# A change to a kernel

A Trainium2 kernel in Tile. Each change is traced through the code before it is run; then its result is given, and at the end why.

## The inputs

From the reference program:

~~~python
D_MODEL = 2048
BATCH = 1
SEQ = 256
DEPTH = 1
D_MIX = D_MODEL
W_ATTN = D_MIX // 4
W_CONV = D_MIX // 4
W_HGRN = D_MIX // 4
W_RET = D_MIX - W_ATTN - W_CONV - W_HGRN
HEAD_DIM = 64
N_ATTN_HEADS = W_ATTN // HEAD_DIM
N_KV_HEADS = 2
WINDOW = 128
ATTN_BLOCK = 128
CONV_WIDTH = 3
HGRN_HEADS = 4
HGRN_DK = W_HGRN // HGRN_HEADS
HGRN_DV = W_HGRN // HGRN_HEADS
HGRN_CHUNK = 64
RET_HEADS = 4
RET_DK = W_RET // RET_HEADS
RET_DV = W_RET // RET_HEADS
RET_CHUNK = 128
N_EXPERTS = 16
N_GROUPS = 4
EXPERTS_PER_GROUP = N_EXPERTS // N_GROUPS
TOP_K = 2
D_EXPERT = 1024
DEEPNORM_ALPHA = (2.0 * DEPTH) ** 0.25
DEEPNORM_BETA = (8.0 * DEPTH) ** -0.25
LN_EPS = 1e-5
HEAD_NORM_EPS = 1e-6
D_IN_PROJ = sum(SPLIT_SIZES)
SPLIT_POINTS = tuple(sum(SPLIT_SIZES[:i + 1]) for i in range(len(SPLIT_SIZES) - 1))
kernel_name = "hybrid_parallel_groups_deepnorm_grouped_moe"
_drawn_inputs = setup_inputs
def setup_inputs(seed: int = 0) -> dict:
    key = jax.random.key(seed)
    ks = jax.random.split(key, 21)
    f32 = jnp.float32
    def nrm(k, shape, scale):
        return jax.random.normal(k, shape, f32) * scale
    gamma0 = 1.0 - 2.0 ** (-5.0 - np.arange(RET_HEADS, dtype=np.float32))
    ret_logit0 = jnp.asarray(np.log(gamma0) - np.log1p(-gamma0), dtype=f32)
    return {
        "x": nrm(ks[0], (BATCH, SEQ, D_MODEL), 1.0),
        "emb_ln_g": 1.0 + nrm(ks[1], (D_MODEL,), 0.02),
        "emb_ln_b": nrm(ks[2], (D_MODEL,), 0.02),
        "w_in": nrm(ks[3], (DEPTH, D_MODEL, D_IN_PROJ), D_MODEL ** -0.5),
        "attn_sink": nrm(ks[4], (DEPTH, N_ATTN_HEADS), 0.5),
        "conv_w": nrm(ks[5], (DEPTH, CONV_WIDTH, W_CONV), CONV_WIDTH ** -0.5),
        "hgrn_lb": nrm(ks[6], (DEPTH, HGRN_HEADS * HGRN_DK), 1.0),
        "hgrn_norm_g": 1.0 + nrm(ks[7], (DEPTH, W_HGRN), 0.02),
        "ret_decay_logit": ret_logit0[None, None, :] + nrm(ks[8], (DEPTH, 2, RET_HEADS), 0.01),
        "ret_norm_g": 1.0 + nrm(ks[9], (DEPTH, W_RET), 0.02),
        "w_out": nrm(ks[10], (DEPTH, D_MIX, D_MODEL), D_MIX ** -0.5 * DEEPNORM_BETA),
        "ln1_g": 1.0 + nrm(ks[11], (DEPTH, D_MODEL), 0.02),
        "ln1_b": nrm(ks[12], (DEPTH, D_MODEL), 0.02),
        "router_w": nrm(ks[13], (D_MODEL, N_EXPERTS), D_MODEL ** -0.5),
        "router_b": nrm(ks[14], (N_EXPERTS,), 0.01),
        "w_gate": nrm(ks[15], (DEPTH, N_EXPERTS, D_MODEL, D_EXPERT), D_MODEL ** -0.5),
        "w_up": nrm(ks[16], (DEPTH, N_EXPERTS, D_MODEL, D_EXPERT), D_MODEL ** -0.5),
        "w_down": nrm(ks[17], (DEPTH, N_EXPERTS, D_EXPERT, D_MODEL), D_EXPERT ** -0.5 * DEEPNORM_BETA),
        "ln2_g": 1.0 + nrm(ks[18], (DEPTH, D_MODEL), 0.02),
        "ln2_b": nrm(ks[19], (DEPTH, D_MODEL), 0.02),
    }
def setup_inputs(seed=0):
    import zlib
    import numpy as np
    out = dict(_drawn_inputs(seed))
    spreads = {}
    factors = {'attn_sink': 92.786,
     'hgrn_norm_g': 23.752,
     'ret_norm_g': 30.106,
     'ln2_g': 22.852,
     'ln2_b': 23.417,
     'router_b': 4.002}
    for name, (base, spread) in spreads.items():
        noise = np.random.default_rng([zlib.crc32(name.encode()), seed]).standard_normal(out[name].shape)
        drawn = base * np.exp(spread * noise) if base else spread * noise
        out[name] = __import__('jax').numpy.asarray(drawn.astype(out[name].dtype))
    for name, factor in factors.items():
        out[name] = (out[name] * factor).astype(out[name].dtype)
    return out
~~~

## The kernel

This version passes the check below. Parts that the changes do not touch are left out, as marked.

~~~python
import math
from contextlib import ExitStack
import concourse.bass as bass
import concourse.tile as tile
from concourse import mybir
from concourse._compat import with_exitstack
from concourse.masks import make_identity
F32 = mybir.dt.float32
F32R = mybir.dt.float32r
BF16 = mybir.dt.bfloat16
I8 = mybir.dt.int8
AF = mybir.ActivationFunctionType
ALU = mybir.AluOpType
AX = mybir.AxisListType
PSUM = bass.MemoryType.PSUM
P = 128
S = 256
D = 2048
KD = D // P
NT = S // P
HEADS = 4
A_HEADS = 8
NE = 16
NG = 4
EG = 4
FE = 1024
CAP = 64
OVF_AT = 4
N_RING_0 = 3
N_RING_A = 11
N_RING_B = 2
N_RING = N_RING_0 + N_RING_A + N_RING_B
WINDOW = 128
LN_EPS = 1e-5
HN_EPS = 1e-6
ALPHA = 2.0 ** 0.25
_SPLIT = dict(a_q=512, a_k=128, a_v=128, c_b=512, c_c=512, c_h=512, g_q=512, g_zf=512, g_zb=512,
              g_i=512, g_o=512, r_q=512, r_k=512, r_v=512, r_g=512)
COL = {}
# ... lines 40 to 43 left out
Y_ATTN, Y_CONV, Y_HGRN, Y_RET = 0, 4, 8, 12
WARM = (12, 12, 3, 3, 22)
AHEAD = (3, 6, 9, 11, 14, 16, 19, 21, 24, 27, 29)
GATHER = {0: ((0, 2), (2, 2)), 2: ((4, 4),), 4: ((8, 4),), 6: ((12, 4),)}
def view(ap, offset, dims):
    return bass.AP(tensor=ap.tensor, offset=ap.offset + offset,
                   ap=[list(ap.ap[0])] + [list(d) for d in dims])
@with_exitstack
def encoder_kernel(ctx, tc, x, emb_ln_g, emb_ln_b, w_in, attn_sink, conv_w, hgrn_lb, hgrn_norm_g,
# ... lines 53 to 55 left out
    V, A, G, T = nc.vector, nc.scalar, nc.gpsimd, nc.tensor
    const = ctx.enter_context(tc.tile_pool(name="const", bufs=1, side="left"))
    stat = ctx.enter_context(tc.tile_pool(name="stat", bufs=4, side="left"))
    acc_pool = ctx.enter_context(tc.tile_pool(name="ps_acc", bufs=4, space=PSUM))
    mix_ps = ctx.enter_context(tc.tile_pool(name="ps_mix", bufs=4, space=PSUM))
    def bank(name):
        return mix_ps.tile([P, 512], F32, name=name, tag="mix")
    def abank(name):
        return acc_pool.tile([P, 512], F32, name=name, tag="acc")
    w_cm = tc.tile_pool(name="wstage", bufs=1, side="left")
    wp = w_cm.__enter__()
    y_cm = tc.tile_pool(name="ypool", bufs=1, side="left")
    yp = y_cm.__enter__()
    ring_0 = ctx.enter_context(tc.tile_pool(name="ring_0", bufs=1, side="right",
                                             reuse_waits="tile"))
    m_cm = tc.tile_pool(name="mixing", bufs=1, side="right")
# ... lines 72 to 79 left out
    def wtile(name):
        if n_ring[0] == N_RING and spare:
            return spare.pop(0)
        i = n_ring[0] % N_RING
        n_ring[0] += 1
        for pool, n in rings:
            if i < n:
                return pool.tile([P, 2048], F32, name=name, tag="w", bufs=n)
            i -= n
    def load_gate_up(e, k0, wi):
        wt = wtile(f"w{wi}_{e}_{k0}").rearrange("p (k f) -> p k f", k=2)
        nc.sync.dma_start(wt, (w_gate, w_up)[wi][0, e, k0 * P:(k0 + 2) * P, :]
                          .rearrange("(k p) f -> p k f", p=P))
        return wt
    def fetch(n):
        for _ in range(n):
            i = len(fetched)
            fetched.append(load_gate_up(0, i // 2 * 2, i % 2))
    x_sb = const.tile([P, NT, D], F32, name="x_sb")
# ... lines 99 to 102 left out
    ident = const.tile([P, P], F32, name="ident")
    make_identity(nc, ident)
    half = const.tile([P, 2 * HEADS], F32, name="half")
    G.memset(half[:], -0.5)
    rows_e = mp.tile([32, P], F32, name="rows_e")
    for i, src in enumerate((emb_ln_g, emb_ln_b)):
        A.dma_start(rows_e[16 * i:16 * i + 16, :], src.rearrange("(k p) -> k p", p=P))
    def wdma(src, k0, c0, n, name):
        raw = wp.tile([P, 2, 512], F32, name=f"raw_{name}", tag="raw", bufs=4)
        nc.sync.dma_start(raw[:, :, :n], src[k0 * P:(k0 + 2) * P, c0:c0 + n]
                          .rearrange("(k p) c -> p k c", p=P))
        return raw
    raws = [wdma(w_in[0], k0, COL["g_zf"], 512, f"g_zf{k0}") for k0 in range(0, 8, 2)]
    NROW = 16 * 4 + 12 + 4 * 3
    rows = const.tile([NROW, P], F32, name="rows")
# ... lines 118 to 123 left out
    dl_bc = const.tile([P, 8], F32, name="dl_bc")
    nc.sync.dma_start(dl_bc[:], ret_decay_logit.rearrange("o a h -> o (a h)").broadcast_to([P, 8]))
    sink_bc = const.tile([P, A_HEADS], F32, name="sink_bc")
    nc.sync.dma_start(sink_bc[:], attn_sink.broadcast_to([P, A_HEADS]))
    rb_bc = const.tile([P, NE], F32, name="rb_bc")
    nc.sync.dma_start(rb_bc[:], router_b.rearrange("(o e) -> o e", o=1).broadcast_to([P, NE]))
    rw_sb = const.tile([P, KD, NE], F32, name="rw_sb")
    nc.sync.dma_start(rw_sb[:], router_w.rearrange("(k p) e -> p k e", p=P))
    def blk(name):
        return mp.tile([P, 1024], F32, name=name, tag="blk", bufs=10)
    def rstd_of(dst, var, eps):
        n = var.shape[-1]
        G.tensor_scalar(dst, var, float(eps), None, op0=ALU.add)
        G.tensor_tensor(out=dst, in0=dst, in1=half[:, :n], op=ALU.pow)
    def affine(i, dst, src, scale, shift):
        if i % 2:
            A.activation(dst, src, AF.Identity, bias=shift, scale=scale)
        else:
            V.tensor_scalar(dst, src, scale, shift, op0=ALU.mult, op1=ALU.add)
    masks = const.tile([P, 7, P], I8, name="masks")
    slot = const.tile([P, CAP], F32, name="slot")
    tri = const.tile([P, P], BF16, name="tri")
    ones_bf = const.tile([P, P], BF16, name="ones_bf")
    ones = const.tile([P, P], F32, name="ones")
    lower = const.tile([P, 4, 4], I8, name="lower")
    cols = const.tile([P, NROW], F32, name="cols")
    lbs = const.tile([P, 4, 4], F32, name="lbs")
    lg = const.tile([P, 8], F32, name="lg")
    dabs = mp.tile([P, 384], F32, name="dabs")
    rpos = mp.tile([P, 384], F32, name="rpos")
    rneg = mp.tile([P, 384], F32, name="rneg")
    def col(base, k):
        return cols[:, base + k:base + k + 1]
    zmask = mp.tile([P, P], I8, name="zmask")
    def level_masks(levels):
        for i in levels:
            m = 1 << i
            mk = masks[:, i, :].rearrange("p (n m) -> p n m", m=m)
            G.affine_select(out=mk, in_=zmask.rearrange("p (n m) -> p n m", m=m),
                            pattern=[[-m, P // m], [0, m]], compare_op=ALU.is_ge, fill=1.0,
                            base=0, channel_multiplier=1)
            G.affine_select(out=mk, in_=mk, pattern=[[m, P // m], [0, m]], compare_op=ALU.is_ge,
                            fill=1.0, base=m - 1, channel_multiplier=-1)
    def router_masks():
        G.iota(slot[:], pattern=[[1, CAP]], base=1, channel_multiplier=0,
               allow_small_or_imprecise_dtypes=True)
        G.memset(ones_bf[:], 1.0)
        G.affine_select(out=tri[:], in_=ones_bf[:], pattern=[[1, P]], compare_op=ALU.is_gt, fill=0.0,
                        base=0, channel_multiplier=-1)
        G.memset(ones[:], 1.0)
        G.affine_select(out=lower[:], in_=zmask[:, :16].rearrange("p (a b) -> p a b", a=4),
                        pattern=[[-1, 4], [1, 4]], compare_op=ALU.is_ge,
                        fill=1.0, base=0, channel_multiplier=0)
    def distances():
        rel = mp.tile([P, 384], F32, name="rel", tag="dec", bufs=2)
        G.iota(rel[:], pattern=[[1, 384]], base=-P, channel_multiplier=-1,
               allow_small_or_imprecise_dtypes=True)
        far = mp.tile([P, 384], F32, name="far", tag="dec", bufs=2)
        G.tensor_scalar(rpos[:], rel[:], 0.0, None, op0=ALU.max)
        G.tensor_scalar(rneg[:], rel[:], -1.0, 0.0, op0=ALU.mult, op1=ALU.max)
        G.tensor_add(dabs[:], rpos[:], rneg[:])
        G.tensor_scalar(far[:], dabs[:], float(WINDOW), 1e30, op0=ALU.is_gt, op1=ALU.mult)
        G.tensor_add(dabs[:], dabs[:], far[:])
    def keep_warm(n):
        pw = bank("pw")
        for _ in range(n):
            T.matmul(pw[:, :P], ident[:], ident[:], start=True, stop=True)
    start = tc.manual_schedule(engines={mybir.EngineType.DVE, mybir.EngineType.Activation})
    start.__enter__()
    cols_e = mp.tile([P, 32], F32, name="cols_e")
    hT_hi = mp.tile([P, KD, S], F32R, name="hT_hi")
    hT_lo = mp.tile([P, KD, S], F32R, name="hT_lo")
    st_e = stat.tile([P, NT, 4, 6], F32, name="st_e", bufs=1)
    mv_e = stat.tile([P, NT, 2], F32, name="mv_e", bufs=1)
    rs_e = stat.tile([P, NT], F32, name="rs_e", bufs=1)
    nmr_e = stat.tile([P, 1], F32, name="nmr_e", bufs=1)
    h32 = {}
    def x_part(t, c):
        return x_sb[:, t, c * 512:(c + 1) * 512]
    def x_stats(t, cs):
        for c in cs:
            V.bn_stats(out=st_e[:, t, c, :], in_=x_part(t, c))
    def x_mean(t):
        V.bn_aggr(out=mv_e[:, t, :], in_=st_e[:, t].rearrange("p a b -> p (a b)"))
        rstd_of(rs_e[:, t:t + 1], mv_e[:, t, 1:2], LN_EPS)
    def x_norm(t, c):
        sl = x_part(t, c)
        if t == 0:
            A.activation(sl, sl, AF.Identity, bias=nmr_e[:], scale=rs_e[:, 0:1])
        else:
            V.tensor_scalar(sl, sl, mv_e[:, 1, 0:1], rs_e[:, 1:2], op0=ALU.subtract, op1=ALU.mult)
    def x_turn(t, c):
        pt = bank(f"pt_x{t}_{c}")
        for j in range(4):
            k = c * 4 + j
            T.transpose(pt[:, j * P:(j + 1) * P], x_sb[:, t, k * P:(k + 1) * P], ident[:])
        h32[t, c] = pt, blk(f"h32_{t}_{c}")[:, :512].rearrange("p (j t) -> p j t", j=4)
    def x_affine(t, c, js, i):
        pt, h = h32[t, c]
        for j in js:
            k = c * 4 + j
            affine(i, h[:, j, :], pt[:, j * P:(j + 1) * P], cols_e[:, k:k + 1],
                   cols_e[:, 16 + k:17 + k])
    def x_hi(t, c, j0=0, n=4):
        k0 = c * 4 + j0
        A.copy(hT_hi[:, k0:k0 + n, t * P:(t + 1) * P], h32[t, c][1][:, j0:j0 + n, :])
    def x_lo(t, c, j0=0, n=4):
        k0 = c * 4 + j0
        (V if t else G).tensor_tensor(out=hT_lo[:, k0:k0 + n, t * P:(t + 1) * P],
                                      in0=h32[t, c][1][:, j0:j0 + n, :],
                                      in1=hT_hi[:, k0:k0 + n, t * P:(t + 1) * P].bitcast(F32),
                                      op=ALU.subtract)
    def w_hi(raw, n, name):
        his = [wp.tile([P, 512], F32R, name=f"hi_{name}_{kk}", tag="hi", bufs=4) for kk in range(2)]
        for kk in range(2):
            A.copy(his[kk][:, :n], raw[:, kk, :n])
        return his
    def w_lo(raw, his, n, name, kks=(0, 1)):
        los = []
        for kk in kks:
            lo = wp.tile([P, 512], F32R, name=f"lo_{name}_{kk}", tag="lo", bufs=4)
            V.tensor_sub(lo[:, :n], raw[:, kk, :n], his[kk][:, :n].bitcast(F32))
            los.append(lo)
        return los
# ... lines 248 to 258 left out
    V.scalar_tensor_tensor(out=nmr_e[:], in0=mv_e[:, 0, 0:1], scalar=-1.0, in1=rs_e[:, 0:1],
                           op0=ALU.mult, op1=ALU.mult)
# ... lines 261 to 267 left out
        def w_split(i):
            raw = raws.pop(0) if raws else wdma(w_in[0], 2 * i, COL["g_zf"], 512, f"g_zf{2 * i}")
            hi = w_hi(raw, 512, f"g_zf{2 * i}")
            return hi, w_lo(raw, hi, 512, f"g_zf{2 * i}")
# ... lines 272 to 324 left out
    def constants():
# ... lines 326 to 336 left out
        lt = mp.tile([P, 3, 8], F32, name="lt")
        V.scalar_tensor_tensor(out=lt[:, 0, :], in0=dl_bc[:], scalar=-1.0, in1=dl_bc[:], op0=ALU.mult,
                               op1=ALU.min)
# ... lines 340 to 350 left out
        V.scalar_tensor_tensor(out=lg[:], in0=lt[:, 2, :], scalar=-2.0, in1=lg[:], op0=ALU.mult,
                               op1=ALU.add)
        yield
    tasks = [constants()]
    def pump():
        while tasks:
            try:
                next(tasks[0])
                return
            except StopIteration:
                tasks.pop(0)
    def drain():
        while tasks:
            pump()
    def wload(src, k0, c0, n, name):
        raw = wdma(src, k0, c0, n, name)
        hi = w_hi(raw, n, name)
        return hi, w_lo(raw, hi, n, name)
    def project(name, ft, tf, chunks=None):
        c0 = COL[name]
# ... lines 371 to 393 left out
    y_hi = yp.tile([P, KD, S], F32R, name="y_hi")
    y_lo = yp.tile([P, KD, S], F32R, name="y_lo")
    def split_y(f, src32, n):
        A.copy(y_hi[:, f:f + n, :], src32)
        V.tensor_sub(y_lo[:, f:f + n, :], src32, y_hi[:, f:f + n, :].bitcast(F32))
    def to_y(name, src, f0, gcol):
        y32 = blk(f"y32_{name}").rearrange("p (f s) -> p f s", f=4)
        for fp in range(2):
# ... lines 402 to 415 left out
    def to_tokens(name, acct):
        o = blk(name).rearrange("p (t f) -> p t f", t=NT)
        for t in range(NT):
            A.copy(o[:, t, :], acct[t][:])
        return o
    def silu_gate(name, acct):
        o = blk(f"s_{name}").rearrange("p (t f) -> p t f", t=NT)
        for t in range(NT):
            A.activation(o[:, t, :], acct[t][:], AF.Sigmoid)
            V.tensor_mul(o[:, t, :], o[:, t, :], acct[t][:])
        return o
    QQ = mp.tile([P, 2, HEADS, S], F32, name="QQ", tag="big", bufs=1)
    KK = ring_0.tile([P, 2, HEADS, S], F32, name="KK", tag="w", bufs=N_RING_0)
    TT = []
    for d, name in ((0, "g_zf"), (1, "g_zb")):
        accs, _ = project(name, 4, 0, None if d else first_chunks())
# ... lines 432 to 443 left out
    accs, _ = project("g_q", 4, 0)
# ... lines 445 to 447 left out
        sl = slice(2 * i, 2 * i + 2)
# ... lines 449 to 469 left out
            def part(arr, j, side):
                return view(arr[:, j, 0, :], side * m, [[2 * m, n2], [1, m]])
            def tot(arr, side, n):
                return view(arr[:, 0, :], side * m, [[2 * m, n2], [0, n]])
# ... lines 474 to 508 left out
    def hgrn_out(gi, sgo):
        yh = blk("yh").rearrange("p (t f) -> p t f", t=NT)
        for b in range(NT):
# ... lines 512 to 517 left out
            ms = stat.tile([P, HEADS], F32, name=f"ms_h{b}", tag="ms")
            sq = mp.tile([P, 512], F32, name=f"sq_h{b}", tag="tmp", bufs=2)
# ... lines 520 to 536 left out
    _, acct = project("g_i", 0, 512)
    fetch(1)
    gi = to_tokens("gi", acct)
    _, acct = project("g_o", 0, 512)
    sgo = silu_gate("g_o", acct)
    tasks.append(hgrn_out(gi, sgo))
    def attention(aq, ak, av):
        def scores(g, b):
            sc = blk(f"sc{b}{g}").rearrange("p (h s) -> p h s", h=4)
            ps = [bank(f"ps{b}{g}{j}") for j in range(2)]
            for hp in range(2):
                for j in range(2):
                    T.matmul(ps[j][:, hp * S:(hp + 1) * S],
                             aq[64 * j:64 * j + 64, g * 2 + hp, b * P:(b + 1) * P],
                             ak[64 * j:64 * j + 64, g, :], start=True, stop=True)
            for hp in range(2):
                for j in range(2):
                    h = g * 4 + hp * 2 + j
                    V.scalar_tensor_tensor(out=sc[:, hp * 2 + j, :],
                                           in0=dabs[:, (1 - b) * P:(1 - b) * P + S],
                                           scalar=-8.0 * 2.0 ** (-(h + 1)),
                                           in1=ps[j][:, hp * S:(hp + 1) * S], op0=ALU.mult,
                                           op1=ALU.add)
            mx = stat.tile([P, 4], F32, name=f"mx{b}{g}", tag="mx")
# ... lines 561 to 563 left out
            es = stat.tile([P, 4], F32, name=f"es{b}{g}", tag="es")
# ... lines 565 to 567 left out
            den = stat.tile([P, 4], F32, name=f"den{b}{g}", tag="den")
            for hh in range(4):
                A.activation(sc[:, hh, :], sc[:, hh, :], AF.Exp, bias=mx[:, hh:hh + 1],
                             scale=0.125, accum_out=den[:, hh:hh + 1])
            V.tensor_add(den[:], den[:], es[:])
            V.reciprocal(den[:], den[:])
# ... lines 574 to 576 left out
        def transposed(g, b, sc, pT):
            for hp in range(2):
                pp = bank(f"pp{b}{g}{hp}")
                for hh in range(2):
                    for sb in range(NT):
                        T.transpose(pp[:, (hh * 2 + sb) * P:(hh * 2 + sb + 1) * P],
                                    sc[:, hp * 2 + hh, sb * P:(sb + 1) * P], ident[:])
                V.tensor_copy(pT[hp][:, :, :, b, :], pp.rearrange("p (h s t) -> p h s t", h=2, s=NT))
        def weighted(g, pT):
            po = bank(f"pa{g}")
            for hp in range(2):
                for j in range(2):
                    for sb in range(NT):
                        T.matmul(po[64 * j:64 * j + 64, hp * S:(hp + 1) * S],
                                 av[:, sb, g * 64:(g + 1) * 64],
                                 pT[hp][:, j, sb].rearrange("p b t -> p (b t)"),
                                 start=(sb == 0), stop=(sb == NT - 1))
            split_y(Y_ATTN + 2 * g, po.rearrange("p (f s) -> p f s", f=2), 2)
        held = []
        for g in range(2):
            pT = [blk(f"pT{g}{hp}").rearrange("p (h s b t) -> p h s b t", h=2, s=NT, b=NT)
                  for hp in range(2)]
            for b in range(NT):
# ... lines 600 to 602 left out
                if held:
                    held.pop(0)()
                    yield
                held.append(lambda g=g, b=b, sc=sc, pT=pT: transposed(g, b, sc, pT))
            held.append(lambda g=g, pT=pT: weighted(g, pT))
        yield
        yield
# ... lines 610 to 612 left out
    accs, _ = project("a_q", 4, 0)
    aq = blk("aq").rearrange("p (f s) -> p f s", f=4)
    for i in range(2):
        A.copy(aq[:, 2 * i:2 * i + 2, :].rearrange("p f s -> p (f s)"), accs[i][:])
    accs, _ = project("a_k", 2, 0)
    akv = blk("akv")
    ak = akv[:, :512].rearrange("p (g s) -> p g s", g=2)
    av = akv[:, 512:768].rearrange("p (t f) -> p t f", t=NT)
    vT = akv[:, 768:1024]
    A.copy(vT, accs[0][:, S:2 * S])
    for g in range(2):
        for hf in range(2):
            A.copy(ak[64 * hf:64 * hf + 64, g, :], accs[0][64 * g:64 * g + 64, :S])
    def value_rows():
        pt = bank("pt_v")
        for t in range(NT):
            T.transpose(pt[:, t * P:(t + 1) * P], vT[:, t * P:(t + 1) * P], ident[:])
        A.copy(akv[:, 512:768], pt[:, :S])
        yield
    tasks.append(value_rows())
    tasks.append(attention(aq, ak, av))
    for c in range(4):
        for par, op in ((emb_ln_g, ALU.mult), (emb_ln_b, ALU.add)):
            bc = mp.tile([P, 512], F32, name=f"bc{c}{op}", tag="tmp", bufs=2)
# ... lines 637 to 641 left out
    def ret_scores(rq, rk, Aret):
        for h in range(HEADS):
            dec = mp.tile([P, 384], F32, name=f"dec{h}", tag="dec", bufs=2)
# ... lines 645 to 648 left out
            V.tensor_add(dec[:, P:2 * P], dec[:, P:2 * P], ident[:])
            pr = bank(f"pr{h}")
            for b in range(NT):
                T.matmul(pr[:, b * S:(b + 1) * S], rk[:, h, b * P:(b + 1) * P], rq[:, h, :],
# ... lines 653 to 657 left out
    def ret_out(Aret, rv, srg):
        yr = blk("yr").rearrange("p (t f) -> p t f", t=NT)
        for b in range(NT):
            po = bank(f"pr_o{b}")
            for h in range(HEADS):
                o = po[:, h * P:(h + 1) * P]
# ... lines 664 to 666 left out
            st = stat.tile([P, HEADS, 6], F32, name=f"st_r{b}", tag="st")
            mv = stat.tile([P, HEADS, 2], F32, name=f"mv_r{b}", tag="mvh")
            for h in range(HEADS):
                V.bn_stats(out=st[:, h, :], in_=po[:, h * P:(h + 1) * P])
                V.bn_aggr(out=mv[:, h, :], in_=st[:, h, :])
            rs = stat.tile([P, HEADS], F32, name=f"rs_r{b}", tag="ms")
# ... lines 673 to 685 left out
    accs, _ = project("r_q", 4, 0)
    rq = blk("rq").rearrange("p (h s) -> p h s", h=HEADS)
    for i in range(2):
        A.copy(rq[:, 2 * i:2 * i + 2, :].rearrange("p h s -> p (h s)"), accs[i][:])
    accs, _ = project("r_k", 4, 0)
    rk = blk("rk").rearrange("p (h s) -> p h s", h=HEADS)
    for i in range(2):
        A.mul(rk[:, 2 * i:2 * i + 2, :].rearrange("p h s -> p (h s)"), accs[i][:], float(P) ** -0.5)
    Aret = mp.tile([P, HEADS, NT, S], F32, name="Aret", tag="big", bufs=1)
    tasks.append(ret_scores(rq, rk, Aret))
    _, acct = project("r_v", 0, 512)
    rv = to_tokens("rv", acct)
    _, acct = project("r_g", 0, 512)
    srg = silu_gate("r_g", acct)
    tasks.append(ret_out(Aret, rv, srg))
    fetch(1)
    grw = const.tile([P, KD, 2, NE], F32, name="grw")
    rsum = const.tile([P, 2, NE], F32, name="rsum")
    def router_sums():
# ... lines 705 to 708 left out
        ksum = stat.tile([P, 2, NE], F32, name="ksum", tag="ksum", bufs=1)
        V.reduce_sum(ksum[:], grw.rearrange("p k i e -> p i e k"), axis=AX.X)
        yield
        pl = bank("prs")
        T.matmul(pl[:, :2 * NE], ones[:], ksum.rearrange("p i e -> p (i e)"), start=True, stop=True)
        V.tensor_copy(rsum[:, 0, :], pl[:, :NE])
        V.tensor_add(rsum[:, 1, :], pl[:, NE:2 * NE], rb_bc[:])
        yield
    tasks.append(router_sums())
    accs, _ = project("c_c", 4, 0)
    cc = blk("cc").rearrange("p (f s) -> p f s", f=4)
    for i in range(2):
        A.copy(cc[:, 2 * i:2 * i + 2, :].rearrange("p f s -> p (f s)"), accs[i][:])
    accs, _ = project("c_h", 4, 0)
    for i in range(2):
        sl = cc[:, 2 * i:2 * i + 2, :].rearrange("p f s -> p (f s)")
        V.tensor_mul(sl, sl, accs[i][:])
    cv = blk("cv").rearrange("p (f s) -> p f s", f=4)
    def convolution():
        for f in range(4):
            w = [col(R_CW, 4 * j + f) for j in range(3)]
            V.tensor_scalar(cv[:, f, 0:1], cc[:, f, 0:1], w[1], None, op0=ALU.mult)
            V.tensor_scalar(cv[:, f, 1:S], cc[:, f, 0:S - 1], w[0], None, op0=ALU.mult)
            V.scalar_tensor_tensor(out=cv[:, f, 1:S], in0=cc[:, f, 1:S], scalar=w[1],
                                   in1=cv[:, f, 1:S], op0=ALU.mult, op1=ALU.add)
            V.scalar_tensor_tensor(out=cv[:, f, 0:S - 1], in0=cc[:, f, 1:S], scalar=w[2],
                                   in1=cv[:, f, 0:S - 1], op0=ALU.mult, op1=ALU.add)
            yield
    tasks.append(convolution())
    accs, _ = project("c_b", 4, 0)
    drain()
    for i in range(2):
        sl = cv[:, 2 * i:2 * i + 2, :].rearrange("p f s -> p (f s)")
# ... lines 742 to 744 left out
    ring_a = ctx.enter_context(tc.tile_pool(name="ring_a", bufs=1, side="right",
                                             reuse_waits="tile"))
    rings.append((ring_a, N_RING_A))
    pre_cm = tc.tile_pool(name="pre", bufs=1, side="right")
    pre = pre_cm.__enter__()
    st1 = const.tile([P, NT, 4, 6], F32, name="st1")
    rlog = const.tile([P, NT, NE], F32, name="rlog")
    strips = const.tile([P, NE], F32, name="strips")
    V.reduce_sum(strips[:], ident.rearrange("p (j e) -> p e j", j=4)[:, :NE, :], axis=AX.X)
    logT = []
    def router_part(n):
        preT = pre.tile([P, NT, 512], F32, name=f"preT{n}", tag="preT")
        for t in range(NT):
            pt = bank(f"ppt{n}{t}")
            for j in range(4):
                T.transpose(pt[:, j * P:(j + 1) * P],
                            x_sb[:, t, n * 512 + j * P:n * 512 + (j + 1) * P], ident[:])
            A.copy(preT[:, t, :], pt[:])
        yield
        if n == 0:
            logT.append(bank("plogT"))
        for j in range(4):
            T.matmul(logT[0][32 * j:32 * j + 32, :S],
# ... lines 768 to 770 left out
    warm = const.tile([P, 1], F32, name="warm")
    A.activation(warm[:], y_hi[:, Y_CONV, 0:1].bitcast(F32), AF.Exp, scale=0.0)
    korder = [8, 10, 12, 14, 0, 2, 4, 6]
    for n in range(4):
        acct = [abank(f"wo{n}_{t}") for t in range(NT)]
        for k0 in korder:
            hi, lo = wload(w_out[0], k0, n * 512, 512, f"o{n}_{k0}")
# ... lines 778 to 793 left out
        for t in range(NT):
            V.bn_stats(out=st1[:, t, n, :], in_=x_sb[:, t, n * 512:(n + 1) * 512])
        tasks.append(router_part(n))
    drain()
    logS = pre.tile([P, NT, 512], F32, name="logS", tag="preT")[:, 0, :S]
    V.tensor_copy(logS, logT[0][:, :S])
    pl = bank("plog")
    for t in range(NT):
        T.matmul(pl[:, t * NE:(t + 1) * NE], logS[:, t * P:(t + 1) * P], strips[:], start=True,
# ... lines 803 to 807 left out
    ring_b = ctx.enter_context(tc.tile_pool(name="ring_b", bufs=1, side="left", reuse_waits="tile"))
    rings.append((ring_b, N_RING_B))
    mo = ctx.enter_context(tc.tile_pool(name="moe", bufs=2, side="left", reuse_waits="tile"))
    mv1 = const.tile([P, NT, 2], F32, name="mv1")
    for t in range(NT):
        V.bn_aggr(out=mv1[:, t, :], in_=st1[:, t].rearrange("p a b -> p (a b)"))
    rs1 = const.tile([P, NT], F32, name="rs1")
    rstd_of(rs1[:], mv1[:, :, 1], LN_EPS)
    nmr1 = const.tile([P, NT], F32, name="nmr1")
    V.scalar_tensor_tensor(out=nmr1[:], in0=mv1[:, :, 0], scalar=-1.0, in1=rs1[:], op0=ALU.mult,
                           op1=ALU.mult)
    def bc_last(ap2, n):
        return ap2.rearrange("p (a o) -> p a o", o=1).to_broadcast([P, ap2.shape[-1], n])
    rt = const.tile([P, 4, NT], F32, name="rt")
    for t in range(NT):
        V.scalar_tensor_tensor(out=rlog[:, t, :], in0=rsum[:, 0, :], scalar=mv1[:, t, 0:1],
                               in1=pl[:, t * NE:(t + 1) * NE], op0=ALU.mult, op1=ALU.subtract)
        V.scalar_tensor_tensor(out=rlog[:, t, :], in0=rlog[:, t, :], scalar=rs1[:, t:t + 1],
                               in1=rsum[:, 1, :], op0=ALU.mult, op1=ALU.subtract)
    V.tensor_reduce(out=rt[:, 0, :], in_=rlog[:], axis=AX.X, op=ALU.min)
    def rows_norm(c):
        for t in range(NT):
            sl = x_sb[:, t, c * 512:(c + 1) * 512]
            A.activation(sl, sl, AF.Identity, bias=nmr1[:, t:t + 1], scale=rs1[:, t:t + 1])
# ... lines 832 to 839 left out
    prob = const.tile([P, NT, NE], F32, name="prob")
    V.tensor_tensor(out=prob[:], in0=rlog[:], in1=bc_last(rt[:, 1, :], NE), op=ALU.mult)
    cmp2 = mo.tile([P, 512], F32, name="cmp2", tag="hh")
    cmp_a, cmp_b = [cmp2[:, 128 * i:128 * i + 128].rearrange("p (n a b) -> p n a b", a=4, b=4)
                    for i in range(2)]
    def ranks(dst, vals, n):
        other = view(vals, 0, [[4, n], [0, 4], [1, 4]])
        mine = view(vals, 0, [[4, n], [1, 4], [0, 4]])
        V.tensor_tensor(out=cmp_a[:, :n], in0=other, in1=mine, op=ALU.is_gt)
        V.tensor_tensor(out=cmp_b[:, :n], in0=other, in1=mine, op=ALU.is_ge)
        V.copy_predicated(cmp_a[:, :n], view(lower[:], 0, [[0, n], [4, 4], [1, 4]]), cmp_b[:, :n])
        V.reduce_sum(dst, cmp_a[:, :n], axis=AX.X)
    probg = prob.rearrange("p t (g e) -> p (t g) e", g=NG)
    rank = const.tile([P, 8, 4], F32, name="rank")
    ranks(rank[:], prob[:, 0, :], 8)
    comb = const.tile([P, 8, 4], F32, name="comb")
    V.scalar_tensor_tensor(out=comb[:], in0=rank[:], scalar=1.5, in1=probg, op0=ALU.is_lt,
                           op1=ALU.mult)
    V.tensor_scalar(rank[:], rank[:], 1.5, None, op0=ALU.is_lt)
    gsc = const.tile([P, 8], F32, name="gsc")
    V.reduce_sum(gsc[:], comb[:], axis=AX.X)
    grank = const.tile([P, 2, 4], F32, name="grank")
    ranks(grank[:], gsc[:], 2)
    sel = const.tile([P, 8, 4], BF16, name="sel")
    gr8 = bc_last(grank.rearrange("p t g -> p (t g)"), 4)
    V.scalar_tensor_tensor(out=sel[:], in0=gr8, scalar=0.5, in1=rank[:], op0=ALU.is_lt, op1=ALU.mult)
    sel_te = sel.rearrange("p (t g) e -> p t (g e)", t=NT)
    pp = bank("ppos")
    T.matmul(pp[:, :NE], tri[:], sel_te[:, 0, :], start=True, stop=True)
    T.matmul(pp[:, NE:2 * NE], ones_bf[:], sel_te[:, 0, :], start=True, stop=False)
# ... lines 870 to 872 left out
    V.scalar_tensor_tensor(out=rank[:], in0=gr8, scalar=0.5, in1=rank[:], op0=ALU.is_lt,
                           op1=ALU.mult)
    sel32 = rank.rearrange("p (t g) e -> p t (g e)", t=NT)
    posm = const.tile([P, NT, NE], F32, name="posm")
    V.scalar_tensor_tensor(out=posm[:], in0=pp[:, :2 * NE].rearrange("p (t e) -> p t e", t=NT),
                           scalar=1.0, in1=sel32, op0=ALU.add, op1=ALU.mult)
    def gather(pr):
        hot = mo.tile([P, NT, 2, CAP], F32, name=f"hot{pr}", tag="hot", bufs=3)
        V.tensor_tensor(out=hot[:], in0=view(slot[:], 0, [[0, NT], [0, 2], [1, CAP]]),
                        in1=view(posm[:, 0, :], 2 * pr, [[NE, NT], [1, 2], [0, CAP]]),
                        op=ALU.is_equal)
        xg = mo.tile([P, KD, P], F32, name=f"xg{pr}", tag="xg")
        def rows_of(k0, n=4):
            pt = bank(f"pg{pr}_{k0}")
            for j in range(n):
                k = k0 + j
                for t in range(NT):
                    T.matmul(pt[:, j * P:(j + 1) * P], x_sb[:, t, k * P:(k + 1) * P],
                             hot[:, t].rearrange("p e s -> p (e s)"), start=(t == 0),
                             stop=(t == NT - 1))
            for j in range(n):
                k = k0 + j
                affine(j, xg[:, k, :], pt[:, j * P:(j + 1) * P], col(R_1G, k), col(R_1B, k))
        return hot, xg, rows_of
    def gate_up(e, xg, before=None):
        ei = e % 2
        pgu = [abank(f"p{n}{e}") for n in ("g", "u")]
        for k0 in range(0, KD, 2):
            if before is not None:
                before(k0)
            for wi in range(2):
                i = k0 + wi
                wt = fetched[i] if e == 0 and i < len(fetched) else load_gate_up(e, k0, wi)
                for kk in range(2):
                    k = k0 + kk
                    for hf in range(2):
                        T.matmul(pgu[wi][64 * hf:64 * hf + 64, :], xg[:, k, ei * CAP:(ei + 1) * CAP],
                                 wt[:, kk, hf * 512:(hf + 1) * 512], start=(k == 0),
                                 stop=(k == KD - 1))
        return pgu
    hot, xg, rows_of = gather(0)
    accum = mo.tile([P, NT, D], F32, name="accum_w", tag="accum", bufs=1)
    spare += [mo.tile([P, D], F32, name="yy_w", tag="yy", bufs=1)[:],
              mo.tile([P, D], F32, name="xg_w", tag="xg")[:], accum[:, 0, :], accum[:, 1, :]]
# ... lines 917 to 922 left out
    V.tensor_tensor(out=comb_te, in0=comb_te, in1=bc_last(rt[:, 2, :], NE), op=ALU.mult)
    cmax = const.tile([P, 1], F32, name="cmax")
    V.reduce_max(cmax[:], pp[:, 2 * NE:3 * NE], axis=AX.X)
    cmax_i = const.tile([P, 1], mybir.dt.int32, name="cmax_i")
    V.tensor_copy(cmax_i[:], cmax[:])
    crest = const.tile([P, NT, NE], F32, name="crest")
    V.scalar_tensor_tensor(out=crest[:], in0=posm[:], scalar=CAP + 0.5, in1=comb_te, op0=ALU.is_gt,
                           op1=ALU.mult)
    def bcast_row(name, base, c):
        pb = bank(name)
        for j in range(4):
            r = base + c * 4 + j
            T.matmul(pb[:, j * P:(j + 1) * P], ident[:NROW, r:r + 1].to_broadcast([NROW, P]),
                     rows[:], start=True, stop=True)
        return pb
    def start_accum():
        for c in range(4):
            sl = slice(c * 512, (c + 1) * 512)
            pb = bcast_row(f"b1g{c}", R_1G, c)
            for t in range(NT):
                V.scalar_tensor_tensor(out=accum[:, t, sl], in0=x_sb[:, t, sl], scalar=ALPHA,
                                       in1=pb[:], op0=ALU.mult, op1=ALU.mult)
            pb = bcast_row(f"b1b{c}", R_1B, c)
            for t in range(NT):
                V.scalar_tensor_tensor(out=accum[:, t, sl], in0=pb[:], scalar=ALPHA,
                                       in1=accum[:, t, sl], op0=ALU.mult, op1=ALU.add)
    eid = const.tile([P, NE], F32, name="eid")
    G.iota(eid[:], pattern=[[1, NE]], base=0, channel_multiplier=0,
           allow_small_or_imprecise_dtypes=True)
    def overflow(t, ht):
        for c in range(4):
            pt = bank(f"opt{t}{c}")
            for j in range(4):
                k = c * 4 + j
# ... lines 957 to 960 left out
        cur = const.tile([P, 1], F32, name=f"ocur{t}")
        V.memset(cur[:], 0.0)
        with tc.For_i(0, NE, 1) as e:
            oh = mo.tile([P, NE], F32, name=f"ooh{t}", tag="ct")
            ce = mo.tile([P, 1], F32, name=f"oce{t}", tag="ct")
# ... lines 966 to 969 left out
            hid = mo.tile([P, 8, P], F32, name=f"ohid{t}", tag="yy", bufs=1)
            def ow(src, name):
                wt = mo.tile([P, 512], F32, name=name, tag="hh")
                nc.sync.dma_start(wt.rearrange("p (o f) -> p o f", o=1),
                                  src.rearrange("o p f -> p o f"))
                return wt
            for fh in range(2):
                pgu = [abank(f"op{n}{t}{fh}") for n in ("g", "u")]
                for k in range(KD):
                    for wi, w in ((0, w_gate), (1, w_up)):
                        wt = ow(w[0, bass.ds(e, 1), k * P:(k + 1) * P, fh * 512:(fh + 1) * 512],
                                f"ow{t}{wi}_{fh}_{k}")
                        for f in range(4):
                            T.matmul(pgu[wi][:, f * P:(f + 1) * P], wt[:, f * P:(f + 1) * P],
                                     ht[:, k, :], start=(k == 0 and f == 0), stop=(k == KD - 1),
                                     skip_group_check=True)
                hv = hid[:, fh * 4:fh * 4 + 4, :].rearrange("p f s -> p (f s)")
# ... lines 987 to 989 left out
            for c in range(4):
                po = bank(f"opo{t}{c}")
                for f in range(8):
                    wt = ow(w_down[0, bass.ds(e, 1), f * P:(f + 1) * P, c * 512:(c + 1) * 512],
                            f"owd{t}{c}{f}")
                    T.matmul(po[:], hid[:, f, :], wt[:], start=(f == 0), stop=(f == 7))
                sl = accum[:, t, c * 512:(c + 1) * 512]
                V.scalar_tensor_tensor(out=sl, in0=po[:], scalar=ce[:, 0:1], in1=sl, op0=ALU.mult,
                                       op1=ALU.add)
    def hidden(e, pgu):
        hh = mo.tile([P, 512], F32, name=f"hh{e}", tag="hh")
        A.activation(hh[:], pgu[0][:], AF.Sigmoid)
        V.tensor_mul(hh[:], hh[:], pgu[0][:])
        V.tensor_mul(hh[:], hh[:], pgu[1][:])
        pt = bank(f"pht{e}")
        for j in range(4):
            T.transpose(pt[:, j * P:(j + 1) * P], hh[:, j * P:(j + 1) * P], ident[:])
        hT = mo.tile([P, 4, P], F32, name=f"hT{e}", tag="hT", bufs=1)
        A.copy(hT.rearrange("p j s -> p (j s)"), pt[:])
        return hT
    def down(e, hT, yy):
        p0 = 64 * (e % 2)
        pd = [abank(f"pd{b}{e}") for b in range(2)]
        for fc in range(8):
            wt = wtile(f"wd_{e}_{fc}")
            nc.sync.dma_start(wt[:], w_down[0, e, fc * P:(fc + 1) * P, :])
            hf, j = fc // 4, fc % 4
            for b in range(2):
                for dh in range(2):
                    T.matmul(pd[b][64 * dh:64 * dh + 64, :], hT[:, j, 64 * hf:64 * hf + 64],
                             wt[:, (2 * b + dh) * 512:(2 * b + dh + 1) * 512], start=(fc == 0),
                             stop=(fc == 7))
        for b in range(2):
            for dh in range(2):
                dst = yy[p0:p0 + 64, (2 * b + dh) * 512:(2 * b + dh + 1) * 512]
                (A.copy if dh else V.tensor_copy)(dst, pd[b][64 * dh:64 * dh + 64, :])
    def weights_of(pr, hot, dup=None):
        hc = mo.tile([P, NT, 2, CAP], F32, name=f"hc{pr}{dup}", tag="hot", bufs=3)
        for i in range(2):
            e = i if dup is None else dup
            V.tensor_tensor(out=hc[:, :, i, :], in0=hot[:, :, e, :],
                            in1=view(comb[:, 0, :], 2 * pr + e, [[NE, NT], [0, CAP]]), op=ALU.mult)
        pt = bank(f"pct{pr}{dup}")
        for t in range(NT):
            T.transpose(pt[:, t * P:(t + 1) * P], hc[:, t].rearrange("p e s -> p (e s)"), ident[:])
        ct = mo.tile([P, S], F32, name=f"ct{pr}{dup}", tag="ct")
        V.tensor_copy(ct[:], pt[:, :S])
        return ct
    def scatter(name, ct, yy, n):
        for c in range(4):
            for t in range(NT):
                ps = bank(f"psc{name}_{t}{c}")
                T.matmul(ps[:], ct[:n, t * P:(t + 1) * P], yy[:n, c * 512:(c + 1) * 512], start=True,
                         stop=True)
                sl = accum[:, t, c * 512:(c + 1) * 512]
                V.tensor_add(sl, sl, ps[:])
    NP = NE // 2
    pending = None
    for pr in range(NP):
        if pr == OVF_AT:
# ... lines 1050 to 1052 left out
            with tc.If(n_max > CAP):
                ht = mo.tile([P, KD, P], F32, name="ohT", tag="xg")
# ... lines 1055 to 1057 left out
        if pr > 0:
            pgu = gate_up(2 * pr, xg)
        ct = weights_of(pr, hot, 0 if lastp else None)
        hT = hidden(2 * pr, pgu)
        if pending is not None:
            scatter(*pending)
        yy = mo.tile([P, D], F32, name=f"yy{pr}", tag="yy", bufs=1)
        down(2 * pr, hT, yy)
        if pr == 0:
            accum = mo.tile([P, NT, D], F32, name="accum", tag="accum", bufs=1)
            start_accum()
        if lastp:
            g2b2 = []
            def before(k0):
                if k0 == 4:
                    scatter("l0", ct, yy, 64)
                elif k0 in (8, 12):
                    gb = wtile(f"ln2_{k0}")
                    for i in range(4):
                        pb = bcast_row(f"b2{k0}{i}", R_2G if k0 == 8 else R_2B, i)
                        A.copy(gb[:, i * 512:(i + 1) * 512], pb[:])
                    g2b2.append(gb)
            pgu = gate_up(2 * pr + 1, xg, before)
            ct = weights_of(pr, hot, 1)
        else:
            pgu = gate_up(2 * pr + 1, xg)
            hot_n, xg_n, rows_of = gather(pr + 1)
            for k0 in range(0, KD, 4):
                rows_of(k0)
        hT = hidden(2 * pr + 1, pgu)
        if not lastp:
            down(2 * pr + 1, hT, yy)
            pending = (f"{pr}", ct, yy, P)
            hot, xg = hot_n, xg_n
    e = NE - 1
    st2 = const.tile([P, NT, 4, 6], F32, name="st2")
    wl = []
    for c in range(4):
        for q in range(2):
            wt = wtile(f"wl_{c}{q}").rearrange("p (k f) -> p k f", k=4)
            nc.sync.dma_start(wt, w_down[0, e, q * 512:(q + 1) * 512, c * 512:(c + 1) * 512]
                              .rearrange("(k p) f -> p k f", p=P))
            wl.append(wt)
    def last_scatter(c, pd):
        yl = mo.tile([P, 512], F32, name=f"yl{c}", tag="hh")[:, :S]
        A.copy(yl, pd[:, :S])
        for dh in range(2):
            ps = bank(f"psl{c}{dh}")
            for t in range(NT):
                T.matmul(ps[:, t * S:(t + 1) * S], ct[64 * dh:64 * dh + 64, t * P:(t + 1) * P],
                         yl[64 * dh:64 * dh + 64, :], start=True, stop=True)
            sl = accum[:, :, c * 512 + dh * S:c * 512 + (dh + 1) * S]
            V.tensor_add(sl, sl, ps.rearrange("p (t f) -> p t f", t=NT))
        for t in range(NT):
            V.bn_stats(out=st2[:, t, c, :], in_=accum[:, t, c * 512:(c + 1) * 512])
    pds = [abank(f"pdl{c}") for c in range(4)]
    with tc.manual_schedule(engines={mybir.EngineType.PE}):
        for i in range(8):
            c, q = i // 2, i % 2
            for j in range(4):
                for dh in range(2):
                    T.matmul(pds[c][64 * dh:64 * dh + 64, :S], hT[:, j, 64 * q:64 * q + 64],
                             wl[i][:, j, dh * S:(dh + 1) * S], start=(q == 0 and j == 0),
                             stop=(q == 1 and j == 3))
            if q == 0 and c > 0:
                last_scatter(c - 1, pds[c - 1])
        last_scatter(3, pds[3])
    mv2 = const.tile([P, NT, 2], F32, name="mv2")
    for t in range(NT):
        V.bn_aggr(out=mv2[:, t, :], in_=st2[:, t].rearrange("p a b -> p (a b)"))
    rs2 = const.tile([P, NT], F32, name="rs2")
    rstd_of(rs2[:], mv2[:, :, 1], LN_EPS)
    nmr2 = const.tile([P, NT], F32, name="nmr2")
    V.scalar_tensor_tensor(out=nmr2[:], in0=mv2[:, :, 0], scalar=-1.0, in1=rs2[:], op0=ALU.mult,
                           op1=ALU.mult)
    for c, t in ((0, 0), (0, 1), (1, 0), (1, 1), (2, 0), (3, 0), (3, 1), (2, 1)):
        if True:
            cs = slice(c * 512, (c + 1) * 512)
            sl = accum[:, t, cs]
            if 2 * c + t < 5:
                A.activation(sl, sl, AF.Identity, bias=nmr2[:, t:t + 1], scale=rs2[:, t:t + 1])
                V.tensor_mul(sl, sl, g2b2[0][:, cs])
                G.tensor_add(sl, sl, g2b2[1][:, cs])
            else:
                V.scalar_tensor_tensor(out=sl, in0=sl, scalar=mv2[:, t, 0:1], in1=g2b2[0][:, cs],
                                       op0=ALU.subtract, op1=ALU.mult)
                V.scalar_tensor_tensor(out=sl, in0=sl, scalar=rs2[:, t:t + 1], in1=g2b2[1][:, cs],
                                       op0=ALU.mult, op1=ALU.add)
            (nc.sync if t else A).dma_start(out[0, t * P:(t + 1) * P, cs], sl)
_INS = ['x', 'emb_ln_g', 'emb_ln_b', 'w_in', 'attn_sink', 'conv_w', 'hgrn_lb', 'hgrn_norm_g',
        'ret_decay_logit', 'ret_norm_g', 'w_out', 'ln1_g', 'ln1_b', 'router_w', 'router_b',
        'w_gate', 'w_up', 'w_down', 'ln2_g', 'ln2_b']
def kernel(**inputs):
    import numpy as np
    import concourse.bacc as bacc
    from concourse.bass_utils import run_bass_kernel_spmd
    nc = bacc.Bacc("TRN2", target_bir_lowering=False, num_devices=1)
    arrays, args = {}, []
    for name in _INS:
        a = np.ascontiguousarray(inputs[name])
        arrays[f"in_{name}"] = a
        args.append(nc.dram_tensor(f"in_{name}", a.shape, mybir.dt.from_np(a.dtype),
                                   kind="ExternalInput").ap())
    args.append(nc.dram_tensor("out_0", (1, S, D), F32, kind="ExternalOutput").ap())
# ... lines 1162 to 1166 left out
~~~

## The check

Each version is built for the chip and then run in the instruction-level simulator with its race detector on. The run must end, and the outputs must be finite and agree with the reference within bounds. A version can fail by a data race, a semaphore race, a deadlock, NaN or inf, wrong values, a read of memory that it has not written, or a refusal by the build. The simulator fills memory that was never written with NaN and refuses most reads of bytes that still belong to an earlier tile. Tile gives a tile its slot at its first write; tiles of one tag take their slots in the order in which the code first writes them, while other ready work may be reordered; a deadlock over slots is found when the kernel is built.

## Change 1, to the kernel above

~~~diff
--- before.py
+++ after.py
@@ -1090,38 +1090,44 @@
             pending = (f"{pr}", ct, yy, P)
             hot, xg = hot_n, xg_n
     e = NE - 1
-    st2 = const.tile([P, NT, 4, 6], F32, name="st2")
+    st2 = const.tile([P, NT, 8, 6], F32, name="st2")
+    blocks = [(0, 512), (512, 512), (1024, 512), (1536, 256), (1792, 256)]
     wl = []
-    for c in range(4):
+    for c0, w in blocks:
         for q in range(2):
-            wt = wtile(f"wl_{c}{q}").rearrange("p (k f) -> p k f", k=4)
-            nc.sync.dma_start(wt, w_down[0, e, q * 512:(q + 1) * 512, c * 512:(c + 1) * 512]
+            wt = wtile(f"wl_{c0}{q}")[:, :4 * w].rearrange("p (k f) -> p k f", k=4)
+            nc.sync.dma_start(wt, w_down[0, e, q * 512:(q + 1) * 512, c0:c0 + w]
                               .rearrange("(k p) f -> p k f", p=P))
             wl.append(wt)
-    def last_scatter(c, pd):
-        yl = mo.tile([P, 512], F32, name=f"yl{c}", tag="hh")[:, :S]
-        A.copy(yl, pd[:, :S])
+    def last_scatter(c0, w, pd):
+        hw = w // 2
+        yl = mo.tile([P, 512], F32, name=f"yl{c0}", tag="hh")[:, :hw]
+        A.copy(yl, pd[:, :hw])
         for dh in range(2):
-            ps = bank(f"psl{c}{dh}")
+            ps = bank(f"psl{c0}{dh}")
             for t in range(NT):
-                T.matmul(ps[:, t * S:(t + 1) * S], ct[64 * dh:64 * dh + 64, t * P:(t + 1) * P],
+                T.matmul(ps[:, t * hw:(t + 1) * hw], ct[64 * dh:64 * dh + 64, t * P:(t + 1) * P],
                          yl[64 * dh:64 * dh + 64, :], start=True, stop=True)
-            sl = accum[:, :, c * 512 + dh * S:c * 512 + (dh + 1) * S]
-            V.tensor_add(sl, sl, ps.rearrange("p (t f) -> p t f", t=NT))
-        for t in range(NT):
-            V.bn_stats(out=st2[:, t, c, :], in_=accum[:, t, c * 512:(c + 1) * 512])
-    pds = [abank(f"pdl{c}") for c in range(4)]
+            sl = accum[:, :, c0 + dh * hw:c0 + (dh + 1) * hw]
+            V.tensor_add(sl, sl, ps[:, :w].rearrange("p (t f) -> p t f", t=NT))
+        for i in range(c0 // S, (c0 + w) // S):
+            for t in range(NT):
+                V.bn_stats(out=st2[:, t, i, :], in_=accum[:, t, i * S:(i + 1) * S])
+    pds = [abank(f"pdl{c0}") for c0, _ in blocks[:4]]
+    pds.append(pds[3])
     with tc.manual_schedule(engines={mybir.EngineType.PE}):
-        for i in range(8):
-            c, q = i // 2, i % 2
+        for i in range(2 * len(blocks)):
+            b, q = i // 2, i % 2
+            hw = blocks[b][1] // 2
+            p0 = P if b == 4 else 0
             for j in range(4):
                 for dh in range(2):
-                    T.matmul(pds[c][64 * dh:64 * dh + 64, :S], hT[:, j, 64 * q:64 * q + 64],
-                             wl[i][:, j, dh * S:(dh + 1) * S], start=(q == 0 and j == 0),
-                             stop=(q == 1 and j == 3))
-            if q == 0 and c > 0:
-                last_scatter(c - 1, pds[c - 1])
-        last_scatter(3, pds[3])
+                    T.matmul(pds[b][64 * dh:64 * dh + 64, p0:p0 + hw],
+                             hT[:, j, 64 * q:64 * q + 64], wl[i][:, j, dh * hw:(dh + 1) * hw],
+                             start=(q == 0 and j == 0), stop=(q == 1 and j == 3))
+            if q == 0 and b > 0:
+                last_scatter(*blocks[b - 1], pds[b - 1])
+        last_scatter(*blocks[4], pds[4][:, P:])
     mv2 = const.tile([P, NT, 2], F32, name="mv2")
     for t in range(NT):
         V.bn_aggr(out=mv2[:, t, :], in_=st2[:, t].rearrange("p a b -> p (a b)"))
~~~

### Trace

1. The diff is one hunk, taken in its order.
- `st2` grows from [P, NT, 4, 6] to [P, NT, 8, 6] in `const`.
- `blocks` lists five column ranges; `wl` takes 10 `wtile` tiles (tag "w") instead of 8, sliced `[:, :4 * w]`.
- `last_scatter(c0, w, pd)`: `yl` (tag "hh"), `ps` (tag "mix"), `sl` follow `hw = w // 2`; `bn_stats` runs on 256 columns.
- `pds`: four `abank` tiles; `pds[4]` is `pds[3]`.
- PE loop: 10 trips, output columns `p0:p0 + hw`, `p0 = 128` for b = 4; the final call reads `pds[4][:, P:]`.

2. Weight loads. Do shapes and coverage agree? Block 0, q = 0: tile [128, 4, 512], source rows 0:512, columns 0:512. Block 3, q = 0: `[:, :1024]` gives [128, 4, 256], source columns 1536:1792. Block 4, q = 1: rows 512:1024, columns 1792:2048. The five ranges cover 0:2048 once. The matmul reads `wl[i][:, j, dh * hw:(dh + 1) * hw]`, at most column 256 for w = 256, all written by the DMA. Source runs are 1 KiB, same dtype on both sides, issued from SP. No out-of-range access here.

3. Ring slots. Can 10 tiles deadlock the ring? `N_RING` = 3 + 11 + 2 = 16. `wtile` takes index `n_ring[0] % 16`, so ten consecutive calls get ten different indices and no `wl` tile waits on another `wl` tile. The danger is `g2b2`: both `gb` tiles live until the final loop, which depends on every `wl` tile. Counting `wtile` calls in `gate_up(15, xg, before)`: `before(8)` takes `ln2_8` at position n; k0 = 8 and 10 take n+1..n+4; `ln2_12` takes n+5; k0 = 12 and 14 take n+6..n+9. `hidden` and `weights_of` take none, and `down` is skipped for the last expert. `wl` therefore takes n+10..n+19. Position n+16 has the ring index of `ln2_8`.

4. That count must be resolved against the passing code, where `wl` takes n+10..n+17 and also reaches n+16. If a ring index were a fixed address, `wl[6]` would wait on `g2b2[0]`, whose readers wait on `wl[6]`, and the passing kernel could not build. So index is not slot: the index picks only the pool, `pool.tile(..., tag="w", bufs=n)`, and the tile gets a free slot of that pool at its first write. A held `gb` removes one slot of its pool and no more. What matters is whether a pool can lose all slots. Pool sizes are 3, 11, 2; the `gb` tiles are 5 positions apart. Both in ring_0 (indices 0..2) or both in ring_b (14, 15) would need a distance of at most 2 either way round, and 5 or 11 is not. Each small pool loses at most one slot, ring_a at most two.

5. With one slot left in ring_b, say, `wl` tiles there pass through it in turn. In each pool the loads are first written in code order, and PE consumes `wl[0]`, `wl[1]`, ... in code order under `manual_schedule`. `wl[i]` waits only on readers of an earlier "w" tile, which are earlier PE matmuls. Those depend on `hT`, on `pds`, and on `last_scatter` work, none of which needs a later SP instruction; the output DMAs on `nc.sync` come after all loads. The absolute value of `n_ring[0]` depends on left-out lines (72 to 79, 917 to 922), but the argument holds for any n. No cycle forms.

6. Accumulator banks. Four `abank` tiles against `bufs=4`; `pgu` of expert 15 is released after `hidden`, which precedes them. The count is unchanged, and the alias adds no allocation.

7. Two groups in `pds[3]`. Does block 4's `start` spoil block 3? PE order: i = 6 (b = 3, q = 0) writes columns 0:128, `start` at j = 0 for dh = 0 (partitions 0:64) and dh = 1 (64:128), different quadrants; then `last_scatter` of block 2; i = 7 finishes block 3 with `stop` at j = 3; i = 8 (b = 4, q = 0) starts at columns 128:256. The Trainium skill, "PSUM — Partial Sum Buffer", states that a first matmul clears the written-bits over the whole bank on its quadrants, not the data, and that matmuls complete in program order. Block 3's group is closed at i = 7, and nothing adds to columns 0:128 afterwards. The sums remain readable. The groups are never open together.

8. The read in the middle of block 4's group. After i = 8, `last_scatter(*blocks[3], pds[3])` runs `A.copy(yl, pd[:, :hw])` on columns 0:128 of the bank, while i = 8 and i = 9 write columns 128:256 of the same bank and quadrants. Is that a collision? The same page warns that different columns of one bank still collide, so ordering is needed on both sides. Before: both accesses are to one tile, and Tile serialises accesses of two engines to one bank within a tile, so the copy waits on i = 8. After: PE's next instructions are the `psl1536` matmuls, whose rhs is `yl[64 * dh:64 * dh + 64, :]`, so they wait on the copy's completion; i = 9 follows them in the fixed PE order. A ScalarE read leaves the bits alone, and that page allows a synchronised read during a group, so i = 9 still adds onto i = 8. The waits run i = 8 → copy → scatter matmuls → i = 9, a chain without a loop.

9. `last_scatter` shapes. w = 512: hw = 256, identical to before, `ps[:, :512]`. w = 256, c0 = 1536: `yl` is [128, 128], all partitions written by dh = 0 and 1. `ps` columns 0:128 (t = 0) and 128:256 (t = 1); `ps[:, :w]` reads exactly those 256 as [128, 2, 128]. `sl` is columns 1536:1664, then 1664:1792. Partitions 64·dh of `pd` hold block columns dh·hw onward, matching `sl`. For c0 = 1792, `pds[4][:, P:][:, :128]` is columns 128:256, written at i = 8 and 9; `sl` ends at 2048. Each dh, a different row tile, has its own `ps` bank. The second `start` in `ps` follows a closed single matmul. `V.tensor_add` has one PSUM input. "hh" (2 slots) and "mix" (4 slots) tiles are released inside each call.

10. Statistics. Is every entry of `st2` written? `range(c0 // S, (c0 + w) // S)`: 0..1, 2..3, 4..5, then 6, then 7. All eight entries for both t are written before `bn_aggr`, each over 256 columns, equal counts, after both dh adds of that block. `bn_aggr` now reads 48 floats instead of 24; the Trainium skill does not say what limit applies to that input. The printed lines show a contiguous fp32 SBUF operand of whole 6-value records, which gives no ground for refusal; a small doubt stays.

11. Space. `st2` grows from 192 to 384 bytes per partition. The total cannot be formed since pool contents are partly left out. The kernel appears tightly packed, so 192 bytes carry some risk of a refusal.

12. Weighing. Indices, coverage and statistics are consistent; the ring cannot lock; the shared bank holds its groups in sequence. No fault is certain. Possible ones, in order met: a build refusal (space), a group check on reading a bank with an open group, then a bank conflict. The riskiest new access is `A.copy(yl, pd[:, :hw])` on `pds[3]` between i = 8 and i = 9; it is closed by the shared tile `pds.append(pds[3])` and by the scatter matmul reading `yl` ahead of i = 9. The version is expected to pass.

Verdict before the run: it passes the check (chance of passing: 77 in 100).

### Result

The version passed the check.

## Why change 1 passed

A near version failed with a data race:

~~~text
PsumBankConflict: PSUM bank conflict (core 0): PE WRITE(psl15360_9952) and the earlier PE WRITE(psl15360_9952) both use PSUM bank 4, partitions 0-31, and nothing orders them: the earlier instruction is PE instruction #4989 and engine PE is only synchronized with PE instructions through #4987. PSUM collision: two Tensor Engine matmuls from different row tiles (stationary operands at SBUF partitions 0 and 64, tiling mode 64x128) write the same PSUM bank quadrant (partitions 0-127 and 0-127) without ordering. The PE array runs different row tiles of one tiling mode concurrently; on trn2 this is NRT error 1004 (PSUM_COLLISION) at 4 or more fp32 columns per matmul and silently wrong sums at 1-2 c [cut]
~~~

From that version to this one:

~~~diff
--- before.py
+++ after.py
@@ -1105,15 +1105,10 @@
         A.copy(yl, pd[:, :hw])
         for dh in range(2):
-            if dh == 0 or w == 512:
-                ps = bank(f"psl{c0}{dh}")
-                f0 = 0
+            ps = bank(f"psl{c0}{dh}")
             for t in range(NT):
-                T.matmul(ps[:, t * S + f0:t * S + f0 + hw],
-                         ct[64 * dh:64 * dh + 64, t * P:(t + 1) * P],
+                T.matmul(ps[:, t * hw:(t + 1) * hw], ct[64 * dh:64 * dh + 64, t * P:(t + 1) * P],
                          yl[64 * dh:64 * dh + 64, :], start=True, stop=True)
-            f0 += hw
-            if f0 == S:
-                sl = accum[:, :, c0 + (dh + 1) * hw - S:c0 + (dh + 1) * hw]
-                V.tensor_add(sl, sl, ps.rearrange("p (t f) -> p t f", t=NT))
+            sl = accum[:, :, c0 + dh * hw:c0 + (dh + 1) * hw]
+            V.tensor_add(sl, sl, ps[:, :w].rearrange("p (t f) -> p t f", t=NT))
         for i in range(c0 // S, (c0 + w) // S):
             for t in range(NT):
~~~

The tightest place is the scatter of the two narrow blocks in `last_scatter`. For dh = 0 and 1 the stationary operand `ct[64 * dh:64 * dh + 64, t * P:(t + 1) * P]` starts at partition 0 and 64, two different row tiles, and both write all 128 output partitions. The rule comes from the Trainium skill, "PSUM — Partial Sum Buffer", and the message agrees: two row tiles of one tiling mode must not write one bank and quadrant without synchronisation, even at disjoint columns. Queue order on TensorE does not supply it.

The line that holds is `ps = bank(f"psl{c0}{dh}")`, run for every dh, so each row tile has its own tile. The kernel before the change had the same protection.

The near version allocated only `if dh == 0 or w == 512`. With w = 256, dh = 1 reused `psl15360` (c0 = 1536, dh = 0): columns 0:128 and 256:384 from partition 0, then 128:256 and 384:512 from partition 64. The single `V.tensor_add` came after both halves, so nothing stood between PE instruction #4989 and the later write in bank 4.

The shared `pds[3]` holds too: block 3's group ends before block 4's `start`. Behaviour on a chip is not run.

The trace in hindsight. Step 9 decided it: "Each dh, a different row tile, has its own `ps` bank" names the line whose absence broke the near version. Steps 7 and 8 closed the shared `pds[3]`. Two statements in the trace are too wide. Step 3's "no `wl` tile waits on another `wl` tile" does not follow from ten different indices, since the index picks only the pool and a held `gb` can leave a small pool one slot short; steps 4 and 5 drop that claim. Step 2's "Source runs are 1 KiB" holds only for w = 256; the 512-wide blocks have 2 KiB runs. Neither touches the result. Step 12 ranked the `A.copy` on `pds[3]` as riskiest; the near run points at the `ps` banks instead.

Step 4 inferred slot assignment partly from the passing kernel building. Step 5 lacked `n_ring[0]`, set in left-out lines; steps 10 and 11 rested on an unknown `bn_aggr` limit and an unformed space total. The pass settles, for build and simulator: 48 floats accepted, 192 more bytes fit, the mid-group read allowed, no ring deadlock.

To carry over. When narrower blocks tempt a change to pack matmul outputs into one PSUM tile, check the start partition of each matmul's stationary operand: writes from different row tiles of one tiling mode to the same quadrants need separate banks, or a wait or an explicit drain between them. For groups that share a bank and quadrant, check that one ends before the next `start`.
